# A change to a kernel

A Trainium2 kernel in Tile for eight cores. Each change is traced through the code before it is run; then its result is given, and at the end why.

## The inputs

From the reference program:

~~~python
D_MODEL = 1024
BATCH = 1
SEQ = 256
DEPTH = 1
C_CONV = D_MODEL
K_CONV = 31
HEAD_DIM = 64
N_HEADS = D_MODEL // HEAD_DIM
N_KV_HEADS = N_HEADS // 8
GROUP = N_HEADS // N_KV_HEADS
WINDOW = 128
Q_BLOCK = 128
N_EXPERTS = 32
TOP_K = 4
D_FF = D_MODEL
SWIGLU_LIMIT = 7.0
SWIGLU_ALPHA = 1.702
MOE_BLOCK = 128
EPS = 1e-5
N_GLU = 2 * C_CONV
N_Q = N_HEADS * HEAD_DIM
N_KV = N_KV_HEADS * HEAD_DIM
N_GATE = 2 * D_MODEL
N_IN = N_GLU + N_Q + 2 * N_KV + N_GATE
kernel_name = "hybrid_conformer_swa_sink_alibi_moe"
_drawn_inputs = setup_float32
def setup_float32(seed: int = 0) -> dict:
    key = jax.random.key(0)
    ks = jax.random.split(key, 26)
    f = jnp.float32
    nrm = lambda k, shape, s: jax.random.normal(k, shape, f) * s
    D, F, E = D_MODEL, D_FF, N_EXPERTS
    return {
        "x": nrm(ks[0], (BATCH, SEQ, D), 1.0),
        "g_mix": 1.0 + nrm(ks[1], (D,), 0.05),
        "w_in": nrm(ks[2], (D, N_IN), D ** -0.5),
        "b_in": nrm(ks[3], (N_IN,), 0.02),
        "conv_w": nrm(ks[4], (K_CONV, C_CONV), K_CONV ** -0.5),
        "conv_b": nrm(ks[5], (C_CONV,), 0.02),
        "conv_ln_g": 1.0 + nrm(ks[6], (C_CONV,), 0.05),
        "conv_ln_b": nrm(ks[7], (C_CONV,), 0.02),
        "w_conv_out": nrm(ks[8], (C_CONV, D), C_CONV ** -0.5),
        "b_conv_out": nrm(ks[9], (D,), 0.02),
        "attn_sinks": nrm(ks[10], (N_HEADS,), 0.5),
        "w_attn_out": nrm(ks[11], (N_Q, D), N_Q ** -0.5),
        "b_attn_out": nrm(ks[12], (D,), 0.02),
        "w_out": nrm(ks[13], (D, D), D ** -0.5),
        "g_ffn": 1.0 + nrm(ks[14], (D,), 0.05),
        "w_router": nrm(ks[15], (D, E), D ** -0.5),
        "b_router": nrm(ks[16], (E,), 0.01),
        "w_gate": nrm(ks[17], (E, D, F), D ** -0.5),
        "b_gate": nrm(ks[18], (E, F), 0.02),
        "w_up": nrm(ks[19], (E, D, F), D ** -0.5),
        "b_up": nrm(ks[20], (E, F), 0.02),
        "w_down": nrm(ks[21], (E, F, D), F ** -0.5),
        "b_down": nrm(ks[22], (E, D), 0.02),
        "g_final": 1.0 + nrm(ks[23], (D,), 0.05),
    }
def setup_float32(seed=0):
    import zlib
    import numpy as np
    out = dict(_drawn_inputs(seed))
    spreads = {}
    factors = {'conv_ln_b': 3.074, 'b_gate': 6.501, 'b_up': 8.0, 'b_down': 6.139}
    for name, (base, spread) in spreads.items():
        noise = np.random.default_rng([zlib.crc32(name.encode()), seed]).standard_normal(out[name].shape)
        drawn = base * np.exp(spread * noise) if base else spread * noise
        out[name] = __import__('jax').numpy.asarray(drawn.astype(out[name].dtype))
    for name, factor in factors.items():
        out[name] = (out[name] * factor).astype(out[name].dtype)
    return out
def setup_inputs():
    return {k: jnp.asarray(v).astype(jnp.bfloat16) for k, v in setup_float32(0).items()}
~~~

## The kernel

This version passes the check below.

~~~python
from contextlib import ExitStack
from concourse import mybir
import concourse.bass as bass
import numpy as np
BF = mybir.dt.bfloat16
F32 = mybir.dt.float32
ALU = mybir.AluOpType
ACT = mybir.ActivationFunctionType
AX = mybir.AxisListType
ENG = mybir.EngineType
G8 = [list(range(8))]
EIGHT = ("core_a", "core_b", "hbm")
CAP = 64
NBUF = 7
NBUF2 = 3
DEPTH = 4
W2 = (7, 8, 9)
EPS = 1e-5
def input_shard_spec():
    v8 = (EIGHT,)
    return {
        "conv_b": v8, "conv_ln_g": v8, "conv_ln_b": v8, "b_conv_out": v8, "b_attn_out": v8,
        "conv_w": (None, EIGHT),
        "w_conv_out": (None, EIGHT), "w_attn_out": (None, EIGHT), "w_out": (EIGHT, None),
        "w_gate": (EIGHT, None, None), "w_up": (EIGHT, None, None), "w_down": (EIGHT, None, None),
        "b_gate": (EIGHT, None), "b_up": (EIGHT, None), "b_down": (EIGHT, None),
        "attn_sinks": (EIGHT,),
    }
def kernel(tc, ins, outs):
    nc = tc.nc
    V, S, P, T, Y = nc.vector, nc.scalar, nc.gpsimd, nc.tensor, nc.sync
    slopes_np = np.array([[-(2.0 ** (-(i + 1) / 2.0)) for i in range(16)]], dtype=np.float32)
    slopes_d = nc.inline_tensor(slopes_np, name="slopes_d")
    def row(ap):
        return ap.rearrange("(o n) -> o n", o=1)
    with ExitStack() as es:
        sb = es.enter_context(tc.sbuf_pool(name="sb", bufs=1))
        wp = es.enter_context(tc.tile_pool(name="wts", bufs=NBUF))
        pp = es.enter_context(tc.psum_pool(name="ps", bufs=8))
        late = es.enter_context(ExitStack())
        early_cm = tc.sbuf_pool(name="early", bufs=1)
        early = early_cm.__enter__()
        es.enter_context(tc.manual_schedule(engines={ENG.PE, ENG.DVE, ENG.Activation, ENG.Pool, ENG.SP}))
        STAG = dict(xg="ug", rv2="og", fin="hfa", ysb="part", part2="rv", x3="sg0", hfb="OT", ob="OT", rmoj="u10", rmfj="u10",
                    hTf="u11", wrf="sg1", g4="aT1", sli="aT0")
        ETAG = dict(wca="x", junk2="hT", sc="dg", gt="wkk", st="pT", dgr="e6", t0="e1", za="e1", tb="e2", sq="e3", vsb="e3b", w1="e4", w2="e5", qw="e1", kw="e2", gw0="e2", gw1="e5",
                    t1="e1", d_="e4", th="e5", dd="e6", yy="dg", dgv="e2")
        def tl(shape, dt=BF, name=None):
            return sb.tile(shape, dt, name=name, tag=STAG.get(name, name))
        def el(shape, dt=BF, name=None):
            return early.tile(shape, dt, name=name, tag=ETAG.get(name, name))
        def ps(name):
            return pp.tile([128, 512], F32, tag="ps", name=name)
        def psb(name):
            return pp.tile([128, 1024], BF, tag="ps", name=name)
        onf = tl([128, 128], F32, name="onf")
        V.memset(onf[:], 1.0 / 1024.0)
        stg = tl([8, 512], F32, name="stg")
        ug = tl([128, 8, 256], name="ug")
        og = tl([128, 8, 256], name="og")
        rv = tl([128, 8, 256], name="rv")
        hfa = tl([128, 2, 1024], name="hfa")
        Wa = tl([128, 2, 32], F32, name="Wa")
        prev = []
        def paced(out, in_, depth=DEPTH):
            d = Y.dma_start(out=out, in_=in_)
            if depth and len(prev) >= depth:
                tc.add_manual_dep(d.ins, prev[-depth].ins.name, mybir.DependencyInfo(mybir.DependencyClass.Sync, mybir.DependencyReason.DATA), reason="pace")
            prev.append(d)
        x = el([128, 2, 1024], name="x")
        xd = ins["x"][0].rearrange("(t p) d -> p t d", p=128)
        b_in = ins["b_in"]
        rowa = tl([50, 128], name="rowa")
        rowb = tl([44, 128], name="rowb")
        wi = ins["w_in"].rearrange("(k p) n -> p k n", p=128)
        wz = el([128, 8, 6, 128], name="wz")
        wo = el([128, 1024], name="wo")
        for t in range(2):
            Y.dma_start(out=x[:, t, :], in_=xd[:, t, :])
        Y.dma_start(out=rowa[42:50, :], in_=ins["g_mix"].rearrange("(j n) -> j n", j=8))
        Y.dma_start(out=rowa[0:42, :], in_=b_in.rearrange("(j n) -> j n", j=42))
        Y.dma_start(out=rowb[0:31, :], in_=ins["conv_w"][:, :])
        Y.dma_start(out=rowb[31:32, :], in_=row(ins["conv_b"]))
        pid = nc.partition_id()
        c128 = pid * 128
        kv = pid // 4
        for j, off in ((0, 0), (1, 1024)):
            S.dma_start(out=wz[:, :, j, :], in_=wi[:, :, bass.ds(c128 + off, 128)])
        wkk = el([128, 8, 128], name="wkk")
        Y.dma_start(out=wkk[:, :, 0:64], in_=wi[:, :, bass.ds(kv * 64 + 3072, 64)])
        Y.dma_start(out=wz[:, :, 2, :], in_=wi[:, :, bass.ds(c128 + 2048, 128)])
        Y.dma_start(out=wz[:, :, 3, 64:128], in_=wi[:, :, bass.ds(kv * 64 + 3200, 64)])
        for j, off in ((4, 3328), (5, 4352)):
            paced(wz[:, :, j, :], wi[:, :, bass.ds(c128 + off, 128)])
        iop = el([128, 128], F32, name="iop")
        P.iota(iop[:], [[1, 128]], base=0, channel_multiplier=-1, allow_small_or_imprecise_dtypes=True)
        mh = tl([128, 2], F32, name="mh")
        V.memset(mh[:], -0.5)
        wrm = tl([128, 2], F32, name="wrm")
        S.activation(wrm[:], mh[:, 0:2], ACT.Tanh)
        onb = tl([128, 128], name="onb")
        V.memset(onb[:], 1.0)
        idb = tl([128, 128], name="idb")
        V.tensor_scalar(idb[:], iop[:], 0.0, None, ALU.is_equal)
        idf = tl([128, 128], F32, name="idf")
        V.tensor_scalar(idf[:], iop[:], 0.0, None, ALU.is_equal)
        on1 = tl([128, 128], F32, name="on1")
        V.memset(on1[:], 1.0)
        u = el([128, 286], name="u")
        V.memset(u[:, 0:30], 0.0)
        def warm(n):
            p_ = ps("warm")
            for i in range(2 * n):
                T.matmul(p_[:, 0:128], onb[:], onb[:], start=True, stop=True)
        kb = tl([128, 1], name="kb")
        for h in range(2):
            P.dma_start(out=kb[h * 64:(h + 1) * 64, :], in_=b_in[3072:3200].rearrange("(n o) -> n o", o=1)[bass.ds(kv * 64, 64), :])
        slp = tl([128, 2], F32, name="slp")
        P.dma_start(out=slp[:], in_=slopes_d[:, bass.ds(pid * 2, 2)].broadcast_to([128, 2]))
        dst = el([128, 384], F32, name="dst")
        P.iota(dst[:, 0:128], [[-1, 128]], base=0, channel_multiplier=1, allow_small_or_imprecise_dtypes=True)
        P.iota(dst[:, 128:384], [[-1, 256]], base=128, channel_multiplier=1, allow_small_or_imprecise_dtypes=True)
        with tc.collective(replica_groups=G8, shared_outs=[stg[:], ug[:], og[:], rv[:], hfa[:], Wa[:]], sems=9) as cc:
            warm(10)
            ss = tl([128, 2], F32, name="ss")
            junk = el([128, 1024], name="junk2")
            V.scalar_tensor_tensor(junk[:], x[:, 0, :], 1.0, x[:, 0, :], ALU.mult, ALU.mult, accum_out=ss[:, 0:1])
            S.activation(junk[:], x[:, 1, :], ACT.Square, accum_out=ss[:, 1:2])
            pts = [psb(f"hTp{k2}") for k2 in range(4)]
            def xt(t):
                for k in range(8):
                    T.transpose(pts[k // 2][:, (k % 2) * 256 + t * 128: (k % 2) * 256 + (t + 1) * 128], x[:, t, k * 128:(k + 1) * 128], idb[:])
            xt(0)
            pr = psb("pr")
            T.transpose(pr[:, 0:50], rowa[:], idb[0:50, 0:50])
            xt(1)
            cv = tl([128, 50], F32, name="cv")
            V.tensor_copy(cv[:], pr[:, 0:50])
            hT = el([128, 8, 256], name="hT")
            rs = tl([128, 2], F32, name="rs")
            for k2 in range(4):
                if k2 < 2:
                    V.tensor_tensor(hT[:, 2 * k2:2 * k2 + 2, :], pts[k2][:, 0:512].rearrange("p (a b) -> p a b", a=2),
                                    cv[:, 42 + 2 * k2:44 + 2 * k2].unsqueeze(2).broadcast_to([128, 2, 256]), ALU.mult)
                    if k2 == 0:
                        V.tensor_scalar(rs[:], ss[:], 1.0 / 1024.0, EPS, ALU.mult, ALU.add)
                else:
                    for kk in range(2):
                        k = k2 * 2 + kk
                        S.activation(hT[:, k, :], pts[k2][:, kk * 256:(kk + 1) * 256], ACT.Copy, scale=cv[:, 42 + k:43 + k])
            P.tensor_tensor(rs[:], rs[:], mh[:, 0:2], ALU.pow)
            def zmm(j, name):
                p_ = ps(name)
                for k in range(8):
                    T.matmul(p_[:, 0:256], wz[:, k, j, :], hT[:, k, :], start=(k == 0), stop=(k == 7))
                return p_
            prw = psb("prw")
            T.transpose(prw[:, 0:32], rowb[0:32, :], idb[0:32, 0:32])
            cw = tl([128, 32], F32, name="cw")
            V.tensor_scalar(cw[:, 0:31], prw[:, 0:31], 0.5, None, ALU.mult)
            V.tensor_copy(cw[:, 31:32], prw[:, 31:32])
            cb = tl([128, 5], F32, name="cb")
            V.tensor_copy(cb[:, 0:3], cv[:, 0:24].rearrange("p (j e) -> p j e", e=8)[:, :, bass.ds(pid, 1)])
            V.tensor_copy(cb[:, 3:5], cv[:, 26:42].rearrange("p (j e) -> p j e", e=8)[:, :, bass.ds(pid, 1)])
            hb = tl([128, 5], F32, name="hb")
            V.tensor_scalar(hb[:], cb[:], 0.5, None, ALU.mult)
            pa = zmm(0, "pglua")
            dgr = el([128, 2, 128], F32, name="dgr")
            for t in range(2):
                V.tensor_scalar(dgr[:, t, :], idf[:], rs[:, t:t + 1], None, ALU.mult)
            prb = ps("prb")
            T.matmul(prb[:, 0:256], on1[:], dgr[:].rearrange("p a b -> p (a b)"), start=True, stop=True)
            rb = el([128, 256], F32, name="rb")
            pb = zmm(1, "pglub")
            dg = el([128, 31, 128], name="dg")
            def diag(eng, lo, hi):
                for k in range(lo, hi):
                    if eng is S:
                        S.activation(dg[:, k, :], idb[:], ACT.Copy, scale=cw[:, k:k + 1])
                    else:
                        eng.tensor_scalar(dg[:, k, :], idb[:], cw[:, k:k + 1], None, ALU.mult)
            diag(V, 0, 5)
            diag(S, 8, 11)
            diag(P, 14, 20)
            S.copy(rb[:], prb[:, 0:256])
            w1 = el([128, 256], F32, name="w1")
            V.tensor_tensor(w1[:], pa[:, 0:256], rb[:], ALU.mult)
            za = el([128, 256], F32, name="za")
            S.activation(za[:], w1[:], ACT.Identity, bias=cb[:, 0:1])
            w2 = el([128, 256], F32, name="w2")
            V.tensor_tensor(w2[:], pb[:, 0:256], rb[:], ALU.mult)
            tb = el([128, 256], F32, name="tb")
            S.activation(tb[:], w2[:], ACT.Tanh, bias=hb[:, 1:2], scale=0.5)
            diag(V, 5, 8)
            diag(S, 11, 14)
            V.scalar_tensor_tensor(u[:, 30:286], tb[:], 1.0, za[:], ALU.add, ALU.mult)
            diag(V, 20, 31)
            P.tensor_copy(wkk[:, :, 64:128], wkk[:, :, 0:64])
            pc = ps("pconv")
            for k in range(31):
                T.matmul(pc[:, 0:256], dg[:, k, :], u[:, k:k + 256], start=(k == 0), stop=(k == 30))
            P.affine_select(dst[:, 0:128], dst[:, 0:128], [[-1, 128]], ALU.is_ge, 1e30, base=0, channel_multiplier=1)
            P.affine_select(dst[:, 128:384], dst[:, 128:384], [[-1, 256]], ALU.is_ge, 1e30, base=128, channel_multiplier=1)
            P.affine_select(dst[:, 128:384], dst[:, 128:384], [[1, 256]], ALU.is_ge, 1e30, base=-1, channel_multiplier=-1)
            snk = tl([128, 2], name="snk")
            P.dma_start(out=snk[:], in_=row(ins["attn_sinks"]).broadcast_to([128, 2]))
            bv = tl([128, 64], name="bv")
            P.dma_start(out=bv[:], in_=row(b_in[3200:3328])[:, bass.ds(kv * 64, 64)].broadcast_to([128, 64]))
            rowc = tl([12, 128], name="rowc")
            for i, nm in enumerate(("conv_ln_g", "conv_ln_b", "b_conv_out", "b_attn_out")):
                P.dma_start(out=rowc[i:i + 1, :], in_=row(ins[nm]))
            P.dma_start(out=rowc[4:12, :], in_=ins["g_ffn"].rearrange("(j n) -> j n", j=8))
            vsb = el([128, 256], name="vsb")
            V.tensor_scalar(vsb[:], pc[:, 0:256], cw[:, 31:32], None, ALU.add)
            sq = el([128, 256], name="sq")
            S.activation(sq[:], vsb[:], ACT.Square)
            st = el([1, 512], F32, name="st")
            pst = [ps("pstat0"), ps("pstat1")]
            T.matmul(pst[0][0:1, 0:256], onb[:, 0:1], vsb[:], start=True, stop=True)
            T.matmul(pst[1][0:1, 0:256], onb[:, 0:1], sq[:], start=True, stop=True)
            V.tensor_copy(st[:, 0:256], pst[0][0:1, 0:256])
            S.copy(st[:, 256:512], pst[1][0:1, 0:256])
            inc = cc.remote_dma_broadcast_einops(stg[:], st[:], remote_sem=cc.sems[0], repeat="R p f -> S (R p) f")
            cc.wait_inc(cc.sems[0], inc, acquire=[stg[:]])
            wca = el([128, 2, 8, 128], name="wca")
            for i, nm in enumerate(("w_conv_out", "w_attn_out")):
                paced(wca[:, i, :, :], ins[nm].rearrange("(k p) n -> p k n", p=128))
            paced(wo[:], ins["w_out"][:, :])
            pk = ps("pk")
            for k in range(8):
                T.matmul(pk[:, 0:256], wkk[:, k, :], hT[:, k, :], start=(k == 0), stop=(k == 7))
            kbf = tl([128, 1], F32, name="kbf")
            V.tensor_copy(kbf[:], kb[:])
            kw = el([128, 256], F32, name="kw")
            V.tensor_tensor(kw[:], pk[:, 0:256], rb[:], ALU.mult)
            kT = el([128, 256], name="kT")
            V.tensor_scalar(kT[:], kw[:], kbf[:], None, ALU.add)
            pq = zmm(2, "pq")
            qw = el([128, 256], F32, name="qw")
            V.tensor_tensor(qw[:], pq[:, 0:256], rb[:], ALU.mult)
            qT = el([128, 256], name="qT")
            V.tensor_scalar(qT[:], qw[:], cb[:, 2:3], 0.125, ALU.add, ALU.mult)
            pv = ps("pv")
            vv = el([128, 2, 64], name="vv")
            for t in range(2):
                for k in range(8):
                    T.matmul(pv[:, t * 64:(t + 1) * 64], hT[:, k, t * 128:(t + 1) * 128], wz[:, k, 3, 64:128], start=(t + k == 0), stop=(t == 1 and k == 7))
            sc = el([128, 2, 384], F32, name="sc")
            mx = tl([128, 2, 2], F32, name="mx")
            for hd in range(2):
                p_ = ps(f"psc{hd}")
                r = slice(hd * 64, hd * 64 + 64)
                T.matmul(p_[:, 0:128], qT[r, 0:128], kT[r, 0:128], start=True, stop=False)
                T.matmul(p_[:, 128:384], qT[r, 128:256], kT[r, 0:256], start=False, stop=True)
                V.scalar_tensor_tensor(sc[:, hd, :], dst[:], slp[:, hd:hd + 1], p_[:, 0:384], ALU.mult, ALU.add)
            snf = tl([128, 2, 1], F32, name="snf")
            nm_ = tl([128, 2, 2], F32, name="nm_")
            ee = tl([128, 2, 2], F32, name="ee")
            V.tensor_reduce(mx[:, :, 0:1], sc[:, :, 0:128], AX.X, ALU.max)
            V.tensor_copy(snf[:, :, 0], snk[:])
            V.tensor_reduce(mx[:, :, 1:2], sc[:, :, 128:384], AX.X, ALU.max)
            for t in range(2):
                V.scalar_tensor_tensor(vv[:, t, :], pv[:, t * 64:(t + 1) * 64], rs[:, t:t + 1], bv[:], ALU.mult, ALU.add)
            V.tensor_tensor(mx[:], mx[:], snf[:].broadcast_to([128, 2, 2]), ALU.max)
            V.tensor_scalar(nm_[:], mx[:], -1.0, None, ALU.mult)
            V.tensor_tensor(ee[:], nm_[:], snf[:].broadcast_to([128, 2, 2]), ALU.add)
            sm = tl([128, 2, 2], F32, name="sm")
            pe = el([128, 2, 384], name="pe")
            for hd in range(2):
                for n, sl in ((0, slice(0, 128)), (1, slice(128, 384))):
                    S.activation(pe[:, hd, sl], sc[:, hd, sl], ACT.Exp, bias=nm_[:, hd, n:n + 1], accum_out=sm[:, hd, n:n + 1])
            S.activation(ee[:], ee[:], ACT.Exp)
            gt = el([128, 2, 256], F32, name="gt")
            gw = [zmm(4, "pgate0")]
            pm = ps("pmean")
            for t in range(2):
                for i in range(2):
                    T.matmul(pm[:, t * 2 + i:t * 2 + i + 1], stg[:, i * 256 + t * 128:i * 256 + (t + 1) * 128], onf[0:8, 0:1], start=(t + i == 0), stop=(t + i == 2))
            pmb = ps("pmb")
            T.matmul(pmb[:, 0:256], onf[0:8, :], stg[:, 0:256], start=True, stop=True)
            pr2 = psb("pr2")
            T.transpose(pr2[:, 0:12], rowc[:], idb[0:12, 0:12])
            gw.append(zmm(5, "pgate1"))
            va = tl([128, 2], F32, name="va")
            pmv = pm[:, 0:4].rearrange("p (t i) -> p i t", t=2)
            vm = tl([128, 2], F32, name="vm")
            V.tensor_copy(vm[:], pmv[:, 0, :])
            V.tensor_tensor(va[:], vm[:], vm[:], ALU.mult)
            V.scalar_tensor_tensor(va[:], pmv[:, 1, :], EPS, va[:], ALU.add, ALU.subtract)
            P.tensor_tensor(va[:], va[:], mh[:], ALU.pow)
            cl = tl([128, 14], F32, name="cl")
            V.tensor_copy(cl[:, 0:12], pr2[:, 0:12])
            V.tensor_scalar(cl[:, 12:14], pr2[:, 0:2], 0.5, None, ALU.mult)
            t0 = el([128, 256], F32, name="t0")
            V.tensor_scalar(t0[:], pc[:, 0:256], cw[:, 31:32], None, ALU.add)
            V.tensor_tensor(t0[:], t0[:], pmb[:, 0:256], ALU.subtract)
            dgv = el([128, 2, 128], F32, name="dgv")
            for t in range(2):
                V.tensor_scalar(dgv[:, t, :], idf[:], va[:, t:t + 1], None, ALU.mult)
            T.matmul(pmb[:, 256:512], on1[:], dgv[:].rearrange("p a b -> p (a b)"), start=True, stop=True)
            V.tensor_tensor(sm[:], sm[:], ee[:], ALU.add)
            V.reciprocal(sm[:], sm[:])
            for hd in range(2):
                for n, sl in ((0, slice(0, 128)), (1, slice(128, 384))):
                    V.tensor_scalar(pe[:, hd, sl], pe[:, hd, sl], sm[:, hd, n:n + 1], None, ALU.mult)
            d_ = el([128, 256], F32, name="d_")
            V.tensor_tensor(d_[:], t0[:], pmb[:, 256:512], ALU.mult)
            dd = el([128, 256], F32, name="dd")
            V.tensor_scalar(dd[:], d_[:], cl[:, 12:13], cl[:, 13:14], ALU.mult, ALU.add)
            th = el([128, 256], F32, name="th")
            S.activation(th[:], dd[:], ACT.Tanh)
            pT = el([128, 2, 3, 128], name="pT")
            for hd in range(2):
                p_ = psb(f"ppT{hd}")
                for b in range(3):
                    T.transpose(p_[:, b * 128:(b + 1) * 128], pe[:, hd, b * 128:(b + 1) * 128], idb[:])
                pt_ = p_[:, 0:384].rearrange("p (a b) -> p a b", a=3)
                if hd == 0:
                    V.tensor_copy(pT[:, hd, :, :], pt_)
                else:
                    S.copy(pT[:, hd, :, :], pt_)
            uT = el([128, 256], name="uT")
            V.scalar_tensor_tensor(uT[:], th[:], 1.0, dd[:], ALU.add, ALU.mult)
            incu = cc.remote_dma_broadcast_einops(ug[:], uT[:], remote_sem=cc.sems[1], repeat="R p f -> S p R f")
            po = ps("po")
            for hd in range(2):
                r = slice(hd * 64, hd * 64 + 64)
                T.matmul(po[r, 0:128], vv[:, 0, :], pT[:, hd, 0, :], start=True, stop=False)
                T.matmul(po[r, 128:256], vv[:, 0, :], pT[:, hd, 1, :], start=False, stop=False)
                T.matmul(po[r, 128:256], vv[:, 1, :], pT[:, hd, 2, :], start=False, stop=True)
            oT = el([128, 256], name="oT")
            V.tensor_copy(oT[:], po[:, 0:256])
            inco = cc.remote_dma_broadcast_einops(og[:], oT[:], remote_sem=cc.sems[2], repeat="R p f -> S p R f")
            cc.wait_inc(cc.sems[1], incu, acquire=[ug[:]])
            cc.wait_inc(cc.sems[2], inco, acquire=[og[:]])
            for i in range(2):
                g_ = el([128, 256], F32, name=f"gw{i}")
                V.tensor_tensor(g_[:], gw[i][:, 0:256], rb[:], ALU.mult)
                S.activation(gt[:, i, :], g_[:], ACT.Tanh, bias=hb[:, 3 + i:4 + i], scale=0.5)
                S.activation(gt[:, i, :], gt[:, i, :], ACT.Copy, bias=0.5, scale=0.5)
            xo = tl([128, 256], name="xo")
            wr = tl([128, 8, 32], name="wr")
            br = tl([32, 32], name="br")
            g4 = tl([4, 2, 256], name="g4")
            bgu = tl([128, 3, 4, 128], name="bgu")
            V.memset(bgu[:], 0.0)
            for t in range(2):
                P.dma_start(out=xo[t * 64:(t + 1) * 64, :], in_=xd[:, t, :][bass.ds(pid * 16, 16), :].rearrange("p (q f) -> (p q) f", q=4))
            P.dma_start(out=wr[:], in_=ins["w_router"].rearrange("(k p) n -> p k n", p=128))
            P.dma_start(out=br[:], in_=row(ins["b_router"]).broadcast_to([32, 32]))
            for i, nm in enumerate(("g_ffn", "g_final")):
                P.dma_start(out=g4[:, i, :], in_=ins[nm].rearrange("(q f) -> q f", q=4))
            sli = tl([4, 128], F32, name="sli")
            P.iota(sli[:].rearrange("p (a b) -> p a b", b=4), [[0, 32], [1, 4]], base=0, channel_multiplier=-1, allow_small_or_imprecise_dtypes=True)
            blk = tl([128, 128], F32, name="blk")
            P.affine_select(blk[:].rearrange("p (a b) -> p a b", b=4), onf[:].rearrange("p (a b) -> p a b", b=4),
                            [[-4, 32], [0, 4]], ALU.is_ge, 0.0, base=0, channel_multiplier=1)
            P.affine_select(blk[:].rearrange("p (a b) -> p a b", b=4), blk[:].rearrange("p (a b) -> p a b", b=4),
                            [[4, 32], [0, 4]], ALU.is_ge, 0.0, base=3, channel_multiplier=-1)
            wrf = tl([128, 8, 32], F32, name="wrf")
            P.tensor_tensor(wrf[:], wr[:], cl[:, 4:12].unsqueeze(2).broadcast_to([128, 8, 32]), ALU.mult)
            brf = tl([32, 32], F32, name="brf")
            P.tensor_copy(brf[:], br[:])
            io64 = tl([128, CAP], F32, name="io64")
            P.iota(io64[:], [[1, CAP]], base=1, channel_multiplier=0, allow_small_or_imprecise_dtypes=True)
            upt = tl([128, 128], name="upt")
            V.tensor_scalar(upt[:], iop[:], 0.0, None, ALU.is_gt)
            warm(8)
            yy = el([128, 2, 256], F32, name="yy")
            for i, a_ in enumerate((ug, og)):
                p_ = ps(f"py{i}")
                for r in range(8):
                    T.matmul(p_[:, 0:256], wca[:, i, r, :], a_[:, r, :], start=(r == 0), stop=(r == 7))
                V.scalar_tensor_tensor(yy[:, i, :], p_[:, 0:256], cl[:, 2 + i:3 + i], gt[:, i, :], ALU.add, ALU.mult)
            yT = el([128, 256], name="yT")
            V.tensor_tensor(yT[:], yy[:, 0, :], yy[:, 1, :], ALU.add)
            part = tl([128, 2048], name="part")
            incs = []
            for t in range(2):
                for hf_ in range(2):
                    p_ = ps(f"px{t}{hf_}")
                    T.matmul(p_[:], yT[:, t * 128:(t + 1) * 128], wo[:, hf_ * 512:(hf_ + 1) * 512], start=True, stop=True)
                    o_ = part[:, t * 1024 + hf_ * 512: t * 1024 + (hf_ + 1) * 512]
                    if hf_ == 0:
                        V.tensor_copy(o_, p_[:])
                    else:
                        S.copy(o_, p_[:])
                inc = cc.remote_dma_broadcast_einops(rv[t * 64:(t + 1) * 64, :, :], part[:, t * 1024:(t + 1) * 1024], remote_sem=cc.sems[3 + t], rearrange="R (S p) (q f) -> S (p q) R f", sizes=dict(q=4))
                incs.append(inc)
            for t in range(2):
                cc.wait_inc(cc.sems[3 + t], incs[t], acquire=[rv[t * 64:(t + 1) * 64, :, :]])
            sel = tl([4, 128], name="sel")
            V.tensor_scalar(sel[:], sli[:], 0.0, None, ALU.is_equal)
            pgq = ps("pgq")
            T.matmul(pgq[:], sel[:], g4[:].rearrange("p a b -> p (a b)"), start=True, stop=True)
            gq = tl([128, 2, 256], name="gq")
            V.tensor_copy(gq[:].rearrange("p a b -> p (a b)"), pgq[:])
            sft = tl([128, 8, CAP], name="sft")
            for i, nm in enumerate(("b_gate", "b_up", "b_down")):
                P.dma_start(out=bgu[0:8, i, :, :], in_=ins[nm].rearrange("e (t f) -> t e f", t=8))
            P.tensor_scalar(bgu[0:8, 2, :, :], bgu[0:8, 2, :, :], 2.0, None, ALU.mult)
            warm(12)
            p2 = ps("px2")
            for r in range(8):
                T.matmul(p2[:, 0:256], idb[:], rv[:, r, :], start=(r == 0), stop=(r == 7))
            x2 = tl([128, 256], F32, name="x2")
            V.tensor_tensor(x2[:], p2[:, 0:256], xo[:], ALU.add)
            def sumsq(src, nm):
                s1 = tl([128, 1], F32, name=nm + "s")
                jk = tl([128, 256], F32, name=nm + "j")
                S.activation(jk[:], src, ACT.Square, accum_out=s1[:])
                return s1
            def rstd(pz, n, nm):
                r1 = tl([n, 1], F32, name=nm)
                V.tensor_scalar(r1[:], pz, EPS, None, ALU.add)
                P.tensor_tensor(r1[:], r1[:], mh[0:n, 0:1], ALU.pow)
                return r1
            s1 = sumsq(x2[:], "rmf")
            pht = ps("pht")
            for j in range(2):
                T.transpose(pht[:, j * 128:(j + 1) * 128], x2[:, j * 128:(j + 1) * 128], idf[:])
            hTf = tl([128, 2, 4, 32], F32, name="hTf")
            V.tensor_copy(hTf[:], pht[:, 0:256].rearrange("p (j a q) -> p j q a", j=2, q=4))
            pz = ps("pz")
            T.matmul(pz[0:32, 0:1], blk[:].rearrange("p (a b) -> p a b", b=4)[:, :, 0], s1[:], start=True, stop=True)
            pz2 = ps("pz2")
            T.matmul(pz2[:, 0:1], blk[:], s1[:], start=True, stop=True)
            r32 = rstd(pz[0:32, 0:1], 32, "r32")
            r128 = rstd(pz2[:, 0:1], 128, "r128")
            pl = ps("plog")
            for q in range(4):
                for j in range(2):
                    T.matmul(pl[0:32, 0:32], hTf[:, j, q, :], wrf[:, q * 2 + j, :], start=(q + j == 0), stop=(q == 3 and j == 1))
            lg = tl([32, 32], F32, name="lg")
            V.scalar_tensor_tensor(lg[:], pl[0:32, 0:32], r32[:], brf[:], ALU.mult, ALU.add)
            m8 = tl([32, 8], F32, name="m8")
            V.max(m8[:], lg[:])
            nmx = tl([32, 1], F32, name="nmx")
            V.tensor_scalar(nmx[:], m8[:, 0:1], -1.0, None, ALU.mult)
            ex = tl([32, 32], F32, name="ex")
            S.activation(ex[:], lg[:], ACT.Exp, bias=nmx[:])
            hfb = tl([128, 256], name="hfb")
            V.scalar_tensor_tensor(hfb[:], x2[:], r128[:], gq[:, 0, :], ALU.mult, ALU.mult)
            inch = [cc.remote_dma_broadcast_einops(hfa[:, t, :], hfb[t * 64:(t + 1) * 64, :], remote_sem=cc.sems[5 + t], repeat="R (p q) f -> S (R p) (q f)", sizes=dict(q=4)) for t in range(2)]
            sl_ = tl([32, 1], F32, name="sl_")
            ew = tl([32, 32], F32, name="ew")
            V.scalar_tensor_tensor(ew[:], lg[:], m8[:, 3:4], ex[:], ALU.is_ge, ALU.mult, accum_out=sl_[:])
            V.reciprocal(sl_[:], sl_[:])
            V.tensor_scalar(ew[:], ew[:], sl_[:], None, ALU.mult)
            incw = [cc.remote_dma_broadcast_einops(Wa[:, t, :], ew[t * 16:(t + 1) * 16, :], remote_sem=cc.sems[7 + t], repeat="R p e -> S (R p) e") for t in range(2)]
            for t in range(2):
                cc.wait_inc(cc.sems[5 + t], inch[t], acquire=[hfa[:, t, :]])
            for t in range(2):
                cc.wait_inc(cc.sems[7 + t], incw[t], acquire=[Wa[:, t, :]])
            warm(14)
            V.tensor_scalar(sft[:], iop[:, 0:8].unsqueeze(2).broadcast_to([128, 8, CAP]), 0.0, None, ALU.is_equal)
        early_cm.__exit__(None, None, None)
        wp2 = late.enter_context(tc.tile_pool(name="wts2", bufs=NBUF2, reuse_waits="tile"))
        wt = {}
        def stream(e, nm):
            t_ = (wp2 if len(wt) in W2 else wp).tile([128, 8, 1024], BF, tag="w", name=f"{nm}{e}")
            src = ins[nm][e].rearrange("(k p) n -> p k n", p=128)
            for k in range(8):
                paced(t_[:, k, :], src[:, k, :])
            wt[(e, nm)] = t_
        for e in range(4):
            stream(e, "w_gate")
            stream(e, "w_up")
            if e:
                stream(e - 1, "w_down")
        stream(3, "w_down")
        Wl = tl([128, 2, 4], F32, name="Wl")
        mk = tl([128, 2, 4], name="mk")
        V.tensor_scalar(mk[:], Wa[:, :, bass.ds(pid * 4, 4)], 0.0, None, ALU.is_gt)
        V.tensor_copy(Wl[:], Wa[:, :, bass.ds(pid * 4, 4)])
        pp_ = ps("ppos")
        T.matmul(pp_[:, 0:4], upt[:], mk[:, 0, :], start=True, stop=False)
        T.matmul(pp_[:, 4:8], onb[:], mk[:, 0, :], start=False, stop=False)
        T.matmul(pp_[:, 4:8], upt[:], mk[:, 1, :], start=False, stop=True)
        pos = tl([128, 2, 4], F32, name="pos")
        V.scalar_tensor_tensor(pos[:], pp_[:, 0:8].rearrange("p (t e) -> p t e", t=2), 1.0, mk[:], ALU.add, ALU.mult)
        O = tl([128, 8, CAP], name="O")
        V.tensor_tensor(O[:], io64[:].unsqueeze(1).broadcast_to([128, 8, CAP]), pos[:].rearrange("p t e -> p (t e)").unsqueeze(2).broadcast_to([128, 8, CAP]), ALU.is_equal)
        xg = tl([128, 8, 4 * CAP], name="xg")
        for k2 in range(4):
            p_ = ps(f"pg{k2}")
            for kk in range(2):
                k = k2 * 2 + kk
                for t in range(2):
                    T.matmul(p_[:, kk * 256:(kk + 1) * 256], hfa[:, t, k * 128:(k + 1) * 128],
                             O[:, t * 4:(t + 1) * 4, :].rearrange("p e s -> p (e s)"), start=(t == 0), stop=(t == 1))
            o_ = xg[:, k2 * 2:k2 * 2 + 2, :].rearrange("p a b -> p (a b)")
            if k2 % 2 == 0:
                V.tensor_copy(o_, p_[:])
            else:
                S.copy(o_, p_[:])
        OW = tl([128, 8, CAP], name="OW")
        hw = tl([128, 8], F32, name="hw")
        V.tensor_scalar(hw[:], Wl[:].rearrange("p t e -> p (t e)"), 0.5, None, ALU.mult)
        P.tensor_tensor(OW[:], O[:], hw[:].unsqueeze(2).broadcast_to([128, 8, CAP]), ALU.mult)
        ysb = tl([128, 2, 1024], name="ysb")
        aTs = {}
        def gate_up(e):
            pgu = []
            for i, nm in enumerate(("w_gate", "w_up")):
                w_ = wt[(e, nm)]
                p_ = ps(f"p{nm}{e}")
                T.matmul(p_[:], bgu[:, i, e, :], sft[:].rearrange("p a b -> p (a b)"), start=True, stop=False)
                for k in range(8):
                    for ft in range(8):
                        o_ = p_[:, ft * 64:(ft + 1) * 64]
                        T.matmul(o_, w_[:, k, ft * 128:(ft + 1) * 128], xg[:, k, e * CAP:(e + 1) * CAP], start=False, stop=(k == 7 and ft == 7))
                pgu.append(p_)
            g1 = sb.tile([128, 512], BF, tag=f"g1{e % 2}", name=f"g1_{e}")
            V.tensor_scalar(g1[:], pgu[0][:], 7.0, None, ALU.min)
            sg = sb.tile([128, 512], BF, tag=f"sg{e % 2}", name=f"sg_{e}")
            S.activation(sg[:], g1[:], ACT.Tanh, scale=0.851)
            u1 = sb.tile([128, 512], BF, tag=f"u1{e % 2}", name=f"u1_{e}")
            V.tensor_scalar(u1[:], pgu[1][:], 7.0, -7.0, ALU.min, ALU.max)
            V.scalar_tensor_tensor(g1[:], u1[:], 1.0, g1[:], ALU.add, ALU.mult)
            aT = sb.tile([128, 8, CAP], BF, tag=f"aT{e % 2}", name=f"aT_{e}")
            V.scalar_tensor_tensor(aT[:].rearrange("p a b -> p (a b)"), sg[:], 1.0, g1[:], ALU.add, ALU.mult)
            aTs[e] = aT
        yTs = {}
        def down(e):
            wd = wt[(e, "w_down")]
            p_ = ps(f"pyt{e}")
            T.matmul(p_[:], bgu[:, 2, e, :], sft[:].rearrange("p a b -> p (a b)"), start=True, stop=False)
            for k in range(8):
                for dt in range(8):
                    T.matmul(p_[:, dt * 64:(dt + 1) * 64], wd[:, k, dt * 128:(dt + 1) * 128], aTs[e][:, k, :], start=False, stop=(k == 7 and dt == 7))
            yt = sb.tile([128, 8, CAP], BF, tag=f"sg{e % 2}", name=f"yt{e}")
            S.copy(yt[:].rearrange("p a b -> p (a b)"), p_[:])
            yTs[e] = yt
        def turn(e):
            r = slice((e % 2) * 64, (e % 2) * 64 + 64)
            p_ = psb(f"pyr{e}")
            for dt in range(8):
                T.transpose(p_[r, dt * 128:(dt + 1) * 128], yTs[e][:, dt, :], idb[:])
            V.tensor_copy(ysb[r, e // 2, 0:512], p_[r, 0:512])
            S.copy(ysb[r, e // 2, 512:1024], p_[r, 512:1024])
        def down_last():
            e = 3
            wd = wt[(e, "w_down")]
            r = slice(64, 128)
            py = [ps(f"pyd{e}{hf_}") for hf_ in range(2)]
            for dt in range(8):
                T.matmul(py[dt // 4][r, (dt % 4) * 128:(dt % 4 + 1) * 128], sft[:, dt, :], bgu[:, 2, e, :], start=(dt % 4 == 0), stop=False)
            for ft in range(8):
                for hf_ in range(2):
                    T.matmul(py[hf_][r, :], aTs[e][:, ft, :], wd[:, ft, hf_ * 512:(hf_ + 1) * 512], start=False, stop=(ft == 7))
            V.tensor_copy(ysb[r, e // 2, 0:512], py[0][r, :])
            S.copy(ysb[r, e // 2, 512:1024], py[1][r, :])
        gate_up(0)
        pow_ = psb("pow")
        for pr_ in range(2):
            for t in range(2):
                T.transpose(pow_[:, (pr_ * 2 + t) * 128:(pr_ * 2 + t + 1) * 128],
                            OW[:, t * 4 + pr_ * 2: t * 4 + pr_ * 2 + 2, :].rearrange("p e s -> p (e s)"), idb[:])
        OT = tl([128, 2, 2, 128], name="OT")
        V.tensor_copy(OT[:].rearrange("p a b c -> p (a b c)"), pow_[:, 0:512])
        gate_up(1)
        down(0)
        gate_up(2)
        turn(0)
        down(1)
        gate_up(3)
        turn(1)
        down(2)
        part2 = tl([128, 2048], name="part2")
        rv2 = tl([128, 8, 256], name="rv2")
        fin = tl([128, 2, 1024], name="fin")
        with tc.collective(replica_groups=G8, shared_outs=[rv2[:], fin[:]], sems=4) as cc:
            pcb = {}
            for t in range(2):
                for hf_ in range(2):
                    cs = slice(hf_ * 512, (hf_ + 1) * 512)
                    p_ = ps(f"pcb{t}{hf_}")
                    T.matmul(p_[:], OT[:, 0, t, :], ysb[:, 0, cs], start=True, stop=False)
                    pcb[(t, hf_)] = p_
            turn(2)
            down_last()
            incs = []
            for t in range(2):
                for hf_ in range(2):
                    cs = slice(hf_ * 512, (hf_ + 1) * 512)
                    p_ = pcb[(t, hf_)]
                    T.matmul(p_[:], OT[:, 1, t, :], ysb[:, 1, cs], start=False, stop=True)
                    o_ = part2[:, t * 1024 + hf_ * 512: t * 1024 + (hf_ + 1) * 512]
                    if hf_ == 0:
                        V.tensor_copy(o_, p_[:])
                    else:
                        S.copy(o_, p_[:])
                incs.append(cc.remote_dma_broadcast_einops(rv2[t * 64:(t + 1) * 64, :, :], part2[:, t * 1024:(t + 1) * 1024], remote_sem=cc.sems[t], rearrange="R (S p) (q f) -> S (p q) R f", sizes=dict(q=4)))
            for t in range(2):
                cc.wait_inc(cc.sems[t], incs[t], acquire=[rv2[t * 64:(t + 1) * 64, :, :]])
            p3 = ps("px3")
            T.matmul(p3[:, 0:256], idf[:], x2[:], start=True, stop=False)
            warm(7)
            for r in range(8):
                T.matmul(p3[:, 0:256], idb[:], rv2[:, r, :], start=False, stop=(r == 7))
            ob = tl([128, 256], name="ob")
            s1 = sumsq(p3[:, 0:256], "rmo")
            pz3 = ps("pz3")
            T.matmul(pz3[:, 0:1], blk[:], s1[:], start=True, stop=True)
            r3 = rstd(pz3[:, 0:1], 128, "r3")
            V.scalar_tensor_tensor(ob[:], p3[:, 0:256], r3[:], gq[:, 1, :], ALU.mult, ALU.mult)
            incs = [cc.remote_dma_broadcast_einops(fin[:, t, :], ob[t * 64:(t + 1) * 64, :], remote_sem=cc.sems[2 + t], repeat="R (p q) f -> S (R p) (q f)", sizes=dict(q=4)) for t in range(2)]
            for t in range(2):
                cc.wait_inc(cc.sems[2 + t], incs[t], acquire=[fin[:, t, :]])
        for t in range(2):
            Y.dma_start(out=outs[0][0][t * 128:(t + 1) * 128, :], in_=fin[:, t, :])
~~~

## The check

Each version is built for the chip and then run in the instruction-level simulator with its race detector on. The run must end, and the outputs must be finite and agree with the reference within bounds. A version can fail by a data race, a semaphore race, a deadlock, NaN or inf, wrong values, a read of memory that it has not written, or a refusal by the build. The simulator fills memory that was never written with NaN and refuses most reads of bytes that still belong to an earlier tile. Tile gives a tile its slot at its first write; tiles of one tag take their slots in the order in which the code first writes them, while other ready work may be reordered; a deadlock over slots is found when the kernel is built. The race detector takes semaphore waits and drains, with what follows from them, as order. Queue order serves between TensorE's matmuls and transposes, except in the row-tile case below; on another engine it does not order a compute instruction's write after an earlier compute instruction's read, whatever the distance. It also counts as data races, when nothing orders them, two engines on one PSUM bank and 32-partition quadrant, reads included; two matmuls from different row tiles of one tiling mode into one bank and quadrant; and two Pool instructions in which different Q7 cores both read or both write the same 16 partitions, the cores being counted from each operand's start partition. A wait on an engine's compute instruction covers its earlier compute instructions. Most reads of SBUF or PSUM bytes last written under another tensor's name are refused, padding included.

## Change 1, to the kernel above

~~~diff
--- before.py
+++ after.py
@@ -11,6 +11,7 @@
 G8 = [list(range(8))]
 EIGHT = ("core_a", "core_b", "hbm")
 CAP = 64
+OVF_ENGINES = (ENG.PE, ENG.DVE, ENG.Activation, ENG.Pool)
 NBUF = 7
 NBUF2 = 3
 DEPTH = 4
@@ -41,7 +42,7 @@
         early_cm = tc.sbuf_pool(name="early", bufs=1)
         early = early_cm.__enter__()
         es.enter_context(tc.manual_schedule(engines={ENG.PE, ENG.DVE, ENG.Activation, ENG.Pool, ENG.SP}))
-        STAG = dict(xg="ug", rv2="og", fin="hfa", ysb="part", part2="rv", x3="sg0", hfb="OT", ob="OT", rmoj="u10", rmfj="u10",
+        STAG = dict(ov="ug", hO="og", aO="rv", gO="u10", sO="sg0", uO="u11", xg="ug", rv2="og", fin="hfa", ysb="part", part2="rv", x3="sg0", hfb="OT", ob="OT", rmoj="u10", rmfj="u10",
                     hTf="u11", wrf="sg1", g4="aT1", sli="aT0")
         ETAG = dict(wca="x", junk2="hT", sc="dg", gt="wkk", st="pT", dgr="e6", t0="e1", za="e1", tb="e2", sq="e3", vsb="e3b", w1="e4", w2="e5", qw="e1", kw="e2", gw0="e2", gw1="e5",
                     t1="e1", d_="e4", th="e5", dd="e6", yy="dg", dgv="e2")
@@ -363,6 +364,7 @@
             P.tensor_copy(brf[:], br[:])
             io64 = tl([128, CAP], F32, name="io64")
             P.iota(io64[:], [[1, CAP]], base=1, channel_multiplier=0, allow_small_or_imprecise_dtypes=True)
+            P.memset(io64[:, 30:64], -5.0)
             upt = tl([128, 128], name="upt")
             V.tensor_scalar(upt[:], iop[:], 0.0, None, ALU.is_gt)
             warm(8)
@@ -551,7 +553,16 @@
                     T.matmul(py[hf_][r, :], aTs[e][:, ft, :], wd[:, ft, hf_ * 512:(hf_ + 1) * 512], start=False, stop=(ft == 7))
             V.tensor_copy(ysb[r, e // 2, 0:512], py[0][r, :])
             S.copy(ysb[r, e // 2, 512:1024], py[1][r, :])
+        pcn = ps("pcn")
+        T.matmul(pcn[0:1, 0:8], onb[:, 0:1], mk[:].rearrange("p t e -> p (t e)"), start=True, stop=True)
+        cn = tl([1, 8], F32, name="cn")
+        V.tensor_copy(cn[:], pcn[0:1, 0:8])
+        V.tensor_tensor(cn[:, 0:4], cn[:, 0:4], cn[:, 4:8], ALU.add)
+        V.tensor_reduce(cn[:, 4:5], cn[:, 0:4], AX.X, ALU.max)
+        cni = tl([1, 1], mybir.dt.int32, name="cni")
+        V.tensor_copy(cni[:], cn[:, 4:5])
         gate_up(0)
+        most = nc.values_load(cni[:], engines=OVF_ENGINES, min_val=0, max_val=256)
         pow_ = psb("pow")
         for pr_ in range(2):
             for t in range(2):
@@ -565,6 +576,53 @@
         turn(0)
         down(1)
         gate_up(3)
+        ov = tl([128, 2, 1024], name="ov")
+        P.memset(ov[:], 0.0)
+        with tc.If(most > 30):
+            Wov = tl([128, 2, 4], F32, name="Wov")
+            V.scalar_tensor_tensor(Wov[:], pos[:], 30.5, Wl[:], ALU.is_gt, ALU.mult)
+            V.tensor_scalar(Wov[:], Wov[:], 0.5, None, ALU.mult)
+            hO = tl([128, 8, 256], name="hO")
+            for k2 in range(4):
+                p_ = psb(f"phO{k2}")
+                for kk in range(2):
+                    for t in range(2):
+                        k = k2 * 2 + kk
+                        T.transpose(p_[:, kk * 256 + t * 128:kk * 256 + (t + 1) * 128], hfa[:, t, k * 128:(k + 1) * 128], idb[:])
+                V.tensor_copy(hO[:, 2 * k2:2 * k2 + 2, :].rearrange("p a b -> p (a b)"), p_[:, 0:512])
+            aO = tl([128, 8, 256], name="aO")
+            for e in range(4):
+                ow = []
+                for nm in ("w_gate", "w_up", "w_down"):
+                    w_ = wp.tile([128, 8, 1024], BF, tag="w", name=f"o{nm}{e}")
+                    P.dma_start(out=w_[:], in_=ins[nm][e].rearrange("(k p) n -> p k n", p=128))
+                    ow.append(w_)
+                for ft in range(8):
+                    pq_ = []
+                    for i in range(2):
+                        p_ = ps(f"pO{i}{e}{ft}")
+                        T.matmul(p_[:, 0:256], bgu[:, i, e, :], sft[:, ft, 0:1].broadcast_to([128, 256]), start=True, stop=False)
+                        for k in range(8):
+                            T.matmul(p_[:, 0:256], ow[i][:, k, ft * 128:(ft + 1) * 128], hO[:, k, :], start=False, stop=(k == 7))
+                        pq_.append(p_)
+                    gO = tl([128, 256], name="gO")
+                    V.tensor_scalar(gO[:], pq_[0][:, 0:256], 7.0, None, ALU.min)
+                    sO = tl([128, 256], name="sO")
+                    S.activation(sO[:], gO[:], ACT.Tanh, scale=0.851)
+                    uO = tl([128, 256], name="uO")
+                    V.tensor_scalar(uO[:], pq_[1][:, 0:256], 7.0, -7.0, ALU.min, ALU.max)
+                    V.scalar_tensor_tensor(gO[:], uO[:], 1.0, gO[:], ALU.add, ALU.mult)
+                    V.scalar_tensor_tensor(aO[:, ft, :], sO[:], 1.0, gO[:], ALU.add, ALU.mult)
+                for t in range(2):
+                    for hf_ in range(2):
+                        p_ = ps(f"pOd{e}{t}{hf_}")
+                        for dt in range(4):
+                            for c in range(2):
+                                T.matmul(p_[c * 64:(c + 1) * 64, dt * 128:(dt + 1) * 128], sft[:, hf_ * 4 + dt, :], bgu[:, 2, e, :], start=(dt == 0), stop=False)
+                        for ft in range(8):
+                            T.matmul(p_[:], aO[:, ft, t * 128:(t + 1) * 128], ow[2][:, ft, hf_ * 512:(hf_ + 1) * 512], start=False, stop=(ft == 7))
+                        o_ = ov[:, t, hf_ * 512:(hf_ + 1) * 512]
+                        V.scalar_tensor_tensor(o_, p_[:], Wov[:, t, e:e + 1], o_, ALU.mult, ALU.add)
         turn(1)
         down(2)
         part2 = tl([128, 2048], name="part2")
@@ -576,7 +634,8 @@
                 for hf_ in range(2):
                     cs = slice(hf_ * 512, (hf_ + 1) * 512)
                     p_ = ps(f"pcb{t}{hf_}")
-                    T.matmul(p_[:], OT[:, 0, t, :], ysb[:, 0, cs], start=True, stop=False)
+                    T.matmul(p_[:], idb[:], ov[:, t, cs], start=True, stop=False)
+                    T.matmul(p_[:], OT[:, 0, t, :], ysb[:, 0, cs], start=False, stop=False)
                     pcb[(t, hf_)] = p_
             turn(2)
             down_last()
~~~

### Trace

1. The hunks in order.
 - `OVF_ENGINES` lists PE, DVE, Activation and Pool.
 - `STAG` gains `ov`→"ug", `hO`→"og", `aO`→"rv", `gO`→"u10", `sO`→"sg0", `uO`→"u11".
 - `P.memset(io64[:, 30:64], -5.0)` follows the iota.
 - A count goes before `gate_up(0)`: bank `pcn`, tiles `cn` and `cni`. `nc.values_load` follows `gate_up(0)`.
 - Between `gate_up(3)` and `turn(1)`: `ov` is zeroed, then `tc.If(most > 30)` holds an overflow path with twelve weight tiles of tag "w" in `wp`, PSUM tiles, and the new tiles.
 - `pcb` now starts with `idb` times `ov`; the `OT` matmul takes `start=False`.

2. `io64`. The iota writes 1..64 and the memset makes columns 30..63 equal -5. Both are Pool instructions on 128 partitions starting at 0, so each Q7 core rewrites its own 16 partitions. `pos` is 0 for unselected tokens and 1..256 otherwise, so -5 never matches. Positions 1..30 stay in the fast path and `pos > 30.5` takes 31 and up. The split is exact.

3. Count. `pcn[0:1, 0:8]` sums `mk`, whose layout is (t, e). Adding columns 0:4 and 4:8 gives per-expert counts, and the maximum goes to `cn[:, 4:5]`, which is converted to int32. The reduce's output and input are disjoint columns. Tile generates the semaphores. The mean count is 256·4/32 = 32, so the branch is likely taken on most cores.

4. Overflow arithmetic. `hO` holds transposed tokens, [128, 8, 256]. The gate bias uses `sft[:, ft, 0:1]`, a one-hot over partitions 0..7, so it picks row ft of `bgu`. For the down bias, c=0 and c=1 write partitions 0..63 and 64..127; `start=(dt == 0)` clears each half's quadrants once, and the later 128-partition matmuls accumulate. `Wov` carries 0.5, matching `hw`, and `b_down` was doubled earlier. The values agree with the fast path.

5. `pcb`. `idb` times `ov[:, t, cs]` starts the bank, then the `OT` product accumulates, and the second `OT` product closes it. `ov` is zeroed on every path, so it is written when the branch is skipped. Closed.

6. Sizes of reused tags. `ov` 2·1024·2 = 4096 B fits `ug` at 8·256·2 = 4096. `hO` and `aO` are 4096 each, equal to `og` and `rv`. `gO`, `sO`, `uO` are 512 B against 1024 B tags. Growth is only `cn`, `cni`, `Wov`, all small.

7. Tag order, since `sb` has `bufs=1`. "ug": `xg` is last read by `gate_up(3)`'s matmuls, then `ov` takes the slot; nothing later needs `xg`. "og" and "rv": `og` and `rv` were finished long before, and `rv2`, `part2` come after the branch. "u10": `u1_2` ended in `gate_up(2)`. "u11": `u1_3` ends with `V.scalar_tensor_tensor(g1[:], u1[:], ...)` in `gate_up(3)`. "sg0": `yt0` was read by `turn(0)`, `sg_2` ended with aT_2, and `yt2` comes in `down(2)`. These waits point backwards, provided `gate_up(3)` can finish.

8. Can `gate_up(3)` finish before the branch? Its `sg` uses `tag=f"sg{e % 2}"`, that is "sg1". The previous tile of "sg1" is `yt1`, from `tag=f"sg{e % 2}"` in `down(1)`. `yt1` is read by `turn(1)`: `T.transpose(p_[r, ...], yTs[e][:, dt, :], idb[:])`. In the code order `down(1)`, `gate_up(3)`, branch, `turn(1)`, that read follows the branch. So `S.activation(sg[:], g1[:], ACT.Tanh, scale=0.851)` for e=3 needs the slot that `yt1` gives up only after `turn(1)`'s eight transposes.

9. Was this wait met before the change? PE ran `gate_up(3)`'s matmuls and then `turn(1)`'s transposes directly. Those transposes need only `yt1`, `idb` and a PSUM slot, not `sg_3`. So PE reached them while Activation waited, and the slot came free. `gate_up(2)` against `turn(0)` works the same way: `sg_2` waits for `yt0`, released by `turn(0)`, with nothing in between on PE.

10. After the change, the queues in the manual schedule are as follows.
 - Activation: `sg_3` (waits for `turn(1)` on PE), then the branch with `S.activation(sO[:], ...)`, then `turn(1)`'s copy.
 - PE: `gate_up(3)` matmuls, then the branch body, then `turn(1)`'s transposes.
 - In the branch on PE, the matmul `T.matmul(p_[:], aO[:, ft, t * 128:...], ow[2]...)` needs `aO`, which DVE makes from `sO[:]`, which Activation makes after `sg_3`.
 The ring is `sg_3` → `turn(1)` transposes → PE's branch body → `aO` → `sO` → `sg_3`. DVE is caught as well: `gate_up(3)`'s `aT_3` reads `sg_3` and stands before `hO`'s copies.

11. Could reordering dissolve it? The five engines are under `tc.manual_schedule`, so PE does not bring `turn(1)` forward, and a Tile `If` is a discrete unit whose contents do not interleave with outside instructions. A skipped branch at run time would leave PE free, but the edges are traced when building, and the slot cycle is then present for the builder.

12. The weight pool. Stream indices 7, 8, 9 sit in `wp2`; `wp` holds nine tiles, of which `w_down2` and `w_down3` are still due for reading after the branch. Five slots remain for the twelve overflow tiles, three per expert. Whether slots rotate strictly is not in the printed lines.

13. Forecast: the arithmetic, spaces and operands hold, but the branch was placed between the first write of `sg_3` and the `turn(1)` read that frees its slot. The ring in step 10 does not depend on timing, so a deadlock over tag "sg1" should be reported, most likely at build.

Verdict before the run: it deadlocks (chance of passing: 5 in 100).

### Result

The version deadlocked.

~~~text
concourse.bass_interp.DeadlockException: Deadlock detected!
Tile sg_3_1633 (needed by I-1634, InstActivation from kernel.py::519) is waiting for a slot of tag 'sg1' of pool 'sb' (bufs=1); all of that tag's slots are held by yt1_1497.
If the tiles on a line above must be live at the same time, raise bufs= for their tag or give some of them another tag.
Core 0, ins I-1637, InstTensorScalarPtr from kernel.py::522 deadlocked waiting for instruction I-1634, InstActivation from kernel.py::519 to complete in instruction I-1637
Core 0, ins I-1639, InstTensorScalarPtr from kernel.py::524 deadlocked waiting for instruction I-1634, InstActivation from kernel.py::519 to complete in instruction I-1639
Core 0, ins I-1639, InstTensorScalarPtr from kernel.py::524 deadlocked waiting for instruction I-1637, InstTensorScalarPtr from kernel.py::522 to complete in instruction I-1639
Core 0, ins I-1642, BassTileConditionalBlock from kernel.py::581 deadlocked waiting for instruction I-1634, InstActivation from kernel.py::519 to start in instruction I-1642
Core 0, ins I-1642, BassTileConditionalBlock from kernel.py::581 deadlocked waiting for instruction I-1639, InstTensorScalarPtr from kernel.py::524 to start in instruction I-1642
Core 0, ins I-2881, InstMatmult from kernel.py::541 deadlocked waiting for instruction I-2863, InstMatmult from kernel.py::621 to start in instruction I-2881
Core 0, ins I-2881, InstMatmult from kernel.py::541 deadlocked waiting for instruction I-1642, BassTileConditionalBlock from kernel.py::581 to start in instruction I-2881
Core 0, ins I-2882, InstMatmult from kernel.py::541 deadlocked waiting for instruction I-2881, InstMatmult from kernel.py::541 to start in instruction I-2882
Core 0, ins I-2882, InstMatmult from kernel.py::541 deadlocked waiting for instruction I-2863, InstMatmult from kernel.py::621 to start in instruction I-2882
Core 0, ins I-2883, InstMatmult from kernels/tile_own_
~~~

## Why change 1 failed

Another version passed the same check. Against the failing version (the hunks that bear on the fault; one other is left out):

~~~diff
--- before.py
+++ after.py
@@ -576,6 +576,7 @@
         turn(0)
         down(1)
         gate_up(3)
+        turn(1)
         ov = tl([128, 2, 1024], name="ov")
         P.memset(ov[:], 0.0)
         with tc.If(most > 30):
@@ -623,7 +621,6 @@
                             T.matmul(p_[:], aO[:, ft, t * 128:(t + 1) * 128], ow[2][:, ft, hf_ * 512:(hf_ + 1) * 512], start=False, stop=(ft == 7))
                         o_ = ov[:, t, hf_ * 512:(hf_ + 1) * 512]
                         V.scalar_tensor_tensor(o_, p_[:], Wov[:, t, e:e + 1], o_, ALU.mult, ALU.add)
-        turn(1)
         down(2)
         part2 = tl([128, 2048], name="part2")
         rv2 = tl([128, 8, 256], name="rv2")
~~~

The rule, from the message, is that tag "sg1" has `bufs=1`, so a tile there gets its slot only when the previous one is released.

`down(1)` writes `yt1` into that tag through `tag=f"sg{e % 2}"`. Its only reader is `turn(1)`: `T.transpose(p_[r, dt * 128:(dt + 1) * 128], yTs[e][:, dt, :], idb[:])`. `gate_up(3)` then needs the same slot for `sg_3`, first written by I-1634, `S.activation(sg[:], g1[:], ACT.Tanh, scale=0.851)`.

The change puts `with tc.If(most > 30):` between `gate_up(3)` and `turn(1)`. I-1642, the conditional block, waits to start for I-1634 and I-1639. I-2881, likely the first transpose of `turn(1)`, waits for I-1642 and for I-2863, likely a branch matmul. I-1634 waits for `yt1`, which those transposes release. That closes the ring.

The passing kernel has the same tag sharing. There `turn(1)` followed `gate_up(3)` directly, so TensorE could run it while `sg_3` waited.

The added `turn(1)` before `ov`, with the old call removed, restores that order and cures the ring rather than silencing it. One further hunk of the repair is not printed here; whether it was needed for the pass is not shown.

On a chip. The build stops while the instructions are being ordered, so no program exists and nothing reaches a chip.

The trace in hindsight. The forecast was right, and for the real cause. Step 8 decided it: `sg_3` needs the slot that `yt1` gives up only in `turn(1)`, now behind the branch. The message names exactly that tile and that holder. Recounted: 4096 B tiles, 1024 B tags, a mean of 256·4/32 = 32, nine tiles in `wp` and five free slots all hold.

Step 10's ring through `aO` and `sO` is longer than the reported one, in which I-1642 itself waits for I-1634. Step 11's "A skipped branch at run time would leave PE free" is a guess, not run. Step 12 left slot rotation in `wp` open; this result does not settle it. Step 13's "most likely at build" is confirmed.

To carry over. When a conditional block is inserted between existing calls under a manual schedule, list the single-buffer tiles first written just before it, and check that the reader which frees each slot is not left behind the block.
